# A change to a kernel

A Trainium2 kernel in raw Bass. Each change is traced through the code before it is run; then its result is given, and at the end why.

## The inputs

From the reference program:

~~~python
D_MODEL = 1024
BATCH = 1
SEQ = 512
DEPTH = 2
GRID_W = 64
CTX_LEN = 256
N_MIXERS = 3
HEAD_DIM = 64
ROPE_BASE = 10000.0
ROPE_PAIRS_PER_AXIS = HEAD_DIM // 4
Q_BLOCK = 128
NORM_EPS = 1e-6
NEG_INF = -1e30
DIFF_HEADS = D_MODEL // (2 * HEAD_DIM)
NA_HEADS = D_MODEL // HEAD_DIM
NA_KH_MAX = 8
NA_KW = 16
SWA_HEADS = D_MODEL // HEAD_DIM
SWA_KV_HEADS = SWA_HEADS // 4
SWA_WINDOW = 128
D_FF = 2816
CONV_W = 3
N_LAYERS_A = (DEPTH + N_MIXERS - 1) // N_MIXERS
N_LAYERS_B = (DEPTH + N_MIXERS - 2) // N_MIXERS
N_LAYERS_C = (DEPTH + N_MIXERS - 3) // N_MIXERS
DEPTH_2 = 1
CHUNK = 64
F_TINY = 1e-30
DN_HEADS = 4
DN_DK = 128
DN_DV = 128
DN_QK = DN_HEADS * DN_DK
DN_V = DN_HEADS * DN_DV
CONV_K = 3
HG_HEADS = 4
HG_DK = 128
HG_DV = 128
HG_K = HG_HEADS * HG_DK
HG_V = HG_HEADS * HG_DV
N_GROUPS = 4
EXPERTS_PER_GROUP = 8
N_EXPERTS = N_GROUPS * EXPERTS_PER_GROUP
TOP_K_IN_GROUP = 2
D_EXPERT = D_MODEL // 2
MOE_BLOCK = 128
N_IN = sum(IN_SIZES)
F32 = jnp.float32
def setup_inputs(seed=0):
    out = dict(first_inputs(seed))
    for name, value in second_inputs(seed + 1).items():
        if name != "x":
            out[name + "_2"] = value
    return out
def setup_inputs(seed=0):
    import zlib
    import numpy as np
    out = dict(_drawn_inputs(seed))
    spreads = {}
    factors = {'ffn_conv_b': 2.927,
     'ctx_2': 6.583,
     'c_ctx_2': 8.0,
     'b_ada_2': 2.958,
     'g_mix_2': 7.435,
     'g_ffn_2': 4.584,
     'g_final_2': 7.38,
     'dn_norm_g_2': 8.0,
     'hg_norm_g_2': 8.0,
     'b_router_grp_2': 37.717,
     'b_router_exp_2': 43.872}
    for name, (base, spread) in spreads.items():
        noise = np.random.default_rng([zlib.crc32(name.encode()), seed]).standard_normal(out[name].shape)
        drawn = base * np.exp(spread * noise) if base else spread * noise
        out[name] = jnp.asarray(drawn.astype(out[name].dtype))
    for name, factor in factors.items():
        out[name] = (out[name] * factor).astype(out[name].dtype)
    return out
~~~

## The kernel

This version passes the check below. Parts that the changes do not touch are left out, as marked.

~~~python
from contextlib import ExitStack, contextmanager
import concourse.bass as bass
import numpy as np
from concourse import mybir
from concourse.alu_op_type import AluOpType as ALU
ACT = mybir.ActivationFunctionType
F32 = mybir.dt.float32
FR = mybir.dt.float32r
U32 = mybir.dt.uint32
I32 = mybir.dt.int32
AX_X = mybir.AxisListType.X
P = 128
D = 1024
KD = D // P
TX, TC = 512, 256
TT = TX + TC
NTX, NTC = TX // P, TC // P
NT = NTX + NTC
# ... lines 19 to 29 left out
HEADS = 4
# ... lines 31 to 39 left out
LEVELS = 7
# ... lines 41 to 81 left out
ADA_FIRST = 2 * KD
# ... lines 83 to 123 left out
        at, k = CONST[name]
# ... lines 125 to 144 left out
    def sem(self, name):
        self.n += 1
        self.fresh.append(self.nc.alloc_semaphore(f"{name}_{self.n}"))
        return self.fresh[-1]
    def sb(self, ctx, name, shape, dt=F32):
        self.n += 1
        t = ctx.enter_context(self.nc.sbuf_tensor(f"{name}_{self.n}", shape, dt))
        self.place[t.name] = self.nc.sbuf_base - 4 * int(np.prod(shape[1:]))
        return t
# ... lines 154 to 165 left out
    def ps(self, ctx, name, shape, dt=F32):
# ... lines 167 to 169 left out
        at, k = CONST[name]
        return self.consts[:, at:at + k]
    def vec(self, name, i=0, k=None):
        at, n = VECS[name]
        return self.vecs[:, at + i:at + i + (n if k is None else k)]
    def row(self, name):
        at, k = ROWS[name]
# ... lines 177 to 187 left out
def at(i, k=1):
    return bass.ds(i, k)
def products(nc, out, left, right, start, stop):
    nc.tensor.matmul(out, left[0], right[0], start=start, stop=False)
    nc.tensor.matmul(out, left[0], right[1], start=False, stop=False)
    return nc.tensor.matmul(out, left[1], right[0], start=False, stop=stop)
def lo_of(engine, lo, value, hi):
    return engine.tensor_tensor(lo, value, hi.bitcast(F32), ALU.subtract)
def ada(K, w, vecs, x, also, pair):
# ... lines 197 to 199 left out
    U = 4
    ident = K.const("ident")
# ... lines 202 to 209 left out
        turned = K.ps(ctx, "ada_turned", [P, ADA_FIRST, 4])
# ... lines 211 to 213 left out
        vecs_full, siluc, laid, columns, also_loaded = (K.sem("ada_" + n) for n in ("vecs", "siluc", "laid", "columns", "also"))
# ... lines 215 to 293 left out
        self.K, self.ring, self.weights, self.segments = K, ring, weights, segments
# ... lines 295 to 297 left out
        spare = [room[:, n, :] for n in range(4, NT)] if room is not None else []
# ... lines 299 to 329 left out
        self.done = min(self.done + n, self.count)
# ... lines 331 to 337 left out
def norm(K, src, dst, weight, scale_at, shift_at, mod=True):
    nc = K.nc
    T = TX
    ones, ident = K.const("ones"), K.const("ident")
# ... lines 342 to 347 left out
        sq, summed, inv, root, scaled, done = (
            K.sem("norm_" + n) for n in ("sq", "summed", "inv", "root", "scaled", "done"))
# ... lines 350 to 392 left out
    def __init__(self, K, ctx, tok, totals, weight=None, room=None, extra=0):
        self.K, self.tok, self.totals, self.weight, self.extra = K, tok, totals, weight, extra
# ... lines 395 to 407 left out
        last = nc.scalar.activation(self.sums[:, 0:self.tok] if n == 0 else self.room[n % 2][0], x, ACT.Square)
# ... lines 409 to 417 left out
        last = nc.vector.tensor_tensor(sums, sums, self.room[n % 2][0], ALU.add)
# ... lines 419 to 429 left out
        last = total(0, self.sums, self.tok + self.extra)
# ... lines 431 to 434 left out
        last = total(512, final[0], self.tok)
# ... lines 436 to 440 left out
        n, own = (self.tok + self.extra) // P, self.tok // P
# ... lines 442 to 451 left out
        last = nc.vector.reciprocal(inv[:, 0:n], ms[:, 0:n])
# ... lines 453 to 471 left out
    def __init__(self, K, ctx, weight, scale_at, shift_at, ctx_tokens, by_column=False, column=None, before=None, later=False):
        self.K, self.weight, self.scale_at, self.shift_at = K, weight, scale_at, shift_at
        self.by_column, self.column, self.before = by_column, column or (lambda t: t), before
# ... lines 475 to 479 left out
        self.hi = K.sb(ctx, "normed_hi", [P, KD, self.T], FR)
        self.lo = K.lo(self.h)
# ... lines 482 to 488 left out
            last = self.K.nc.tensor.matmul(spread[:, t * P:(t + 1) * P], one.broadcast_to([P, P]), self.K.const("ident"),
                                           start=True, stop=True)
# ... lines 491 to 542 left out
        self.K, self.sources = K, sources
# ... lines 544 to 570 left out
    def high(self, act):
        for u in range(len(self.sources)):
            act.wait_ge(self.full[u], 16 * self.halves[u])
            self.K.nc.scalar.copy(self.hi[u][:], self.raw[u][:]).then_inc(self.hi_done[u], 1)
# ... lines 575 to 578 left out
    def lower(self, dve):
        for u in range(len(self.sources)):
            dve.wait_ge(self.hi_done[u], 1)
            lo_of(self.K.nc.vector, self.lo[u][:], self.raw[u][:], self.hi[u][:])
# ... lines 583 to 638 left out
        self.K, self.slots = K, slots
        self.raw, self.hi, self.lo = (tiles[0].raw + tiles[1].raw, tiles[0].hi + tiles[1].hi, tiles[0].lo + tiles[1].lo)
# ... lines 641 to 650 left out
    def high(self, act, n):
        u = self.slots[n]
        act.wait_ge(self.full[u], 16 * self.loads(n))
        self.K.nc.scalar.copy(self.hi[u][:], self.raw[u][:]).then_inc(self.high_done[u], 1)
# ... lines 655 to 667 left out
    def multiply(self, pe, acc, chunks, ready, right, parts, between=None):
# ... lines 669 to 686 left out
def normed_features(K, first, w, columns, tok, evac, pair, extra, wrap, following=None, aside=None, room=None, also=()):
# ... lines 688 to 753 left out
        self.K, self.qk = K, qk
# ... lines 755 to 757 left out
        self.turn = K.rotary[:, 2 * TX:2 * TX + P]
# ... lines 759 to 763 left out
        part = self.qk[:, n, 0:TX]
# ... lines 765 to 767 left out
        acc, part, tt = self.acc[:, n % 2, :], self.qk[:, n, 0:TX], self.K.nc.vector.tensor_tensor
# ... lines 769 to 889 left out
def residual(K, src, w, gate_at, tok, early, extra, following=None):
# ... lines 891 to 894 left out
        hi = K.sb(ctx, "res_hi", [P, KD, tok], FR)
        lo = K.lo(src)
# ... lines 897 to 945 left out
def ffn(K, first, w_up, w_down, counts, taps, bias, gate_at, tok, aside, urgent, both, following, context=None, after=None):
# ... lines 947 to 960 left out
        own = K.sb(ctx, "up_w", [P, KD, 2, P])
# ... lines 962 to 1188 left out
def head_norm(K, src, chunks, tok, dst, a, eps, gain, sums=None):
    nc = K.nc
    parts = ((0, TX), (TX, TT)) if tok == TT else ((0, tok),)
    pick, ident = K.const("pick"), K.const("ident")
# ... lines 1193 to 1204 left out
        sq_full, summed, inv, root, split, spread_full, done = (
            K.sem("hn_" + n) for n in ("sq", "summed", "inv", "root", "split", "spread", "done"))
# ... lines 1207 to 1261 left out
def differential(K, q, k, v, o, rs, following):
# ... lines 1263 to 1265 left out
    ident = K.const("ident")
    with ExitStack() as ctx:
# ... lines 1268 to 1270 left out
        inv, part = (K.sb(ctx, n, [P, 2]) for n in ("inv", "part"))
        lam = K.sb(ctx, "lam", [P, 1])
        S = K.ps(ctx, "scores", [P, 2, 3 * 512])
        R = K.ps(ctx, "turned", [P, 2, 512])
# ... lines 1275 to 1303 left out
            def turn(g):
                pe.wait_ge(a_ready, g + 1)
                for kt in range(0 if g % NT < NTX else NTX, NT):
                    last = nc.tensor.transpose(R[:, kt // 3, kt % 3 * P:(kt % 3 + 1) * P], prob[:, g % 2, 0, kt * P:(kt + 1) * P], ident)
                last.then_inc(t_ready, 1)
# ... lines 1309 to 1362 left out
        def _(act):
# ... lines 1364 to 1368 left out
            def exps(g):
# ... lines 1370 to 1386 left out
            def outputs(g):
                hh, qt = divmod(g, NT)
                act.wait_ge(t_ready, g + 2)
                nc.scalar.copy(o[:, hh, qt * P:(qt + 1) * P], R[:, 0, 3 * P:4 * P]).then_inc(t_out, 1)
# ... lines 1391 to 1400 left out
def neighbourhood(K, q, k, v, o, bias, bias_rows, following):
# ... lines 1402 to 1404 left out
    ident = K.const("ident")
    window = K.const("window").unsqueeze(1).broadcast_to([P, NSLOT, GRID_W])
    with ExitStack() as ctx:
# ... lines 1408 to 1412 left out
        S = K.ps(ctx, "scores", [P, 2, 3 * 512])
        R = K.ps(ctx, "turned", [P, 2, 512])
        first_half, s_ready, biased, m_ready, e_done, w_ready, x_ready, x_out, o_done = (
            K.sem("nat_" + n) for n in ("first_half", "scores", "biased", "max", "exp", "weights", "values", "values_out", "done"))
        turned = [K.sem("nat_turned") for _ in range(3)]
        turned_out = [K.sem("nat_turned_out") for _ in range(3)]
# ... lines 1419 to 1432 left out
        def _(pe):
            def scores(g):
# ... lines 1435 to 1438 left out
                low, high = (q[64 * j:64 * j + 64, hh, qt * P:(qt + 1) * P] for j in range(2))
# ... lines 1440 to 1444 left out
            def turn(g, i):
                pe.wait_ge(e_done, g + 1)
                if i == 0 and g >= 1:
                    pe.wait_ge(turned_out[2], g)
                elif i == 1 and g >= 1:
                    pe.wait_ge(x_out, g)
                elif i == 2:
                    pe.wait_ge(turned_out[0], g + 1)
                for c in range(4):
                    j, kt = divmod(4 * i + c, NT)
                    last = nc.tensor.transpose(R[:, i % 2, c * P:(c + 1) * P], prob[:, g % 2, j, kt * P:(kt + 1) * P], ident)
                last.then_inc(turned[i], 1)
# ... lines 1457 to 1480 left out
        def _(dve):
# ... lines 1482 to 1508 left out
            def outputs(g):
                hh, qt = divmod(g, NTX)
                dve.wait_ge(x_out, g + 1)
                nc.vector.tensor_tensor(o[:, hh, qt * P:(qt + 1) * P], both_parts[:, g % 2, P:2 * P], both_parts[:, g % 2, 0:P],
                                        ALU.mult).then_inc(o_done, 1)
# ... lines 1514 to 1525 left out
        def _(act):
            def exps(g):
# ... lines 1528 to 1558 left out
def first_block(K, io):
    nc = K.nc
    for i in range(2):
        kind = "a" if i == 0 else "b"
        tok = TT if i == 0 else TX
        K.mod = K.mods[:, i]
        w, wo = io[kind + "_wqkv"][0], io[kind + "_wo"][0]
        with ExitStack() as ctx:
            v = K.sb(ctx, "v", [P, NT, D])
            if i == 0:
# ... lines 1569 to 1572 left out
                qk = K.sb(ctx, "qk", [P, 2 * KD, TT])
# ... lines 1574 to 1622 left out
def dn_inputs(K, first, w, dst, masks, pair):
# ... lines 1624 to 1628 left out
    with ExitStack() as ctx:
        own = Ahead(K, ctx, "dni", [P, KD, P], None, None)
# ... lines 1631 to 1690 left out
def dn_gates(K, h, w, beta, g):
    nc = K.nc
    with ExitStack() as ctx:
# ... lines 1694 to 1702 left out
        w_full, w_split, summed, biased, exped, done = (
            K.sem("ba_" + n) for n in ("w", "split", "summed", "biased", "exped", "done"))
# ... lines 1705 to 1709 left out
        def _(pe):
# ... lines 1711 to 1716 left out
            for t in range(NT):
                last = nc.tensor.transpose(acc[:, t, :], rows[:, t * P:(t + 1) * P], K.const("ident")[0:16, 0:16])
            last.then_inc(summed, 1)
        @block.vector
        def _(dve):
# ... lines 1722 to 1728 left out
            nc.vector.tensor_copy(beta[:], acc[:, :, 0:8])
            nc.vector.tensor_tensor(y[:], acc[:, :, 8:16], K.row("dt_bias").unsqueeze(1).broadcast_to([P, NT, 8]), ALU.add)
# ... lines 1731 to 1735 left out
            nc.vector.scalar_tensor_tensor(g[:], l[:], -1.0, rate[:].unsqueeze(1).broadcast_to([P, NT, 8]),
# ... lines 1737 to 1739 left out
        def _(act):
            act.wait_ge(biased, 1)
            nc.scalar.activation(e[:], e[:], ACT.Exp)
            nc.scalar.activation(rate[:], K.row("a_log"), ACT.Exp)
# ... lines 1744 to 1746 left out
            act.sem_inc(exped, 1)
            nc.scalar.activation(beta[:], beta[:], ACT.Sigmoid).then_inc(done, 1)
            act.wait_ge(done, 1)
def steps_of(d):
    c = list(range(NTX, NT)) + list(range(NTX)) if d == 0 else list(range(NT - 1, NTX - 1, -1)) + list(range(NTX - 1, -1, -1))
    return c
def last_of(d):
    return P - 1 if d == 0 else 0
def across(t, lev, lo, hi):
    s, size = 1 << lev, NT * P
    spread = t[:, 0:2 * (size + s)].rearrange("p (h x) -> p h x", h=2)[:, :, 0:size]
    blocks = spread.rearrange("p h (b g t) -> p h b g t", g=2, t=s)[:, :, lo * P // (2 * s):hi * P // (2 * s), 0, :]
    return blocks.rearrange("p h b t -> p b h t")
def paired(t, lev):
    return t.rearrange("p (b h t) -> p b h t", h=2, t=1 << lev)
def deltanet(K, qkv, beta, g, o, following):
    nc = K.nc
# ... lines 1764 to 1783 stand in the diff
        T_all, U_all = whole(T), whole(U)
        qe, att = (K.sb(ctx, "dn_" + n, [P, 2, NTX, P]) for n in ("qe", "att"))
        S = K.sb(ctx, "dn_S", [P, 2, 2, P])
        vn = K.sb(ctx, "dn_vn", [P, 2, 2, P])
# ... lines 1788 to 1803 stand in the diff
            for rows, first in ((K.x_rows, 0), (K.y_rows, NE)):
                for b in range(first, NE + NOVER):
                    sp.dma_start(rows[b * MB:(b + 1) * MB, :].rearrange("p (s n) -> p s n", n=256),
                                 zero[0:MB].unsqueeze(1).broadcast_to([MB, D // 256, 256])).then_inc(K.x_zeroed, 16)
            following.load(sp)
            sp.wait_ge(K.x_zeroed, 16 * K.n_zeroing)
# ... lines 1810 to 1824 stand in the diff
                            pool.wait_ge(u_done, it * UNITS + (n - 2) * 2 + q + 1)
                        nc.gpsimd.tensor_tensor(AL[:, n % 2, own, :], AT[:, own, :],
# ... lines 1827 to 1887 stand in the diff
                def second_products(lev, q):
                    n = lev * 2 + q
                    pe.wait_ge(p_out, it * TURNS + n - 1)
                    pe.wait_ge(v_out, it * TURNS + n - 1)
                    if lev < LEVELS - 1:
                        for c in range(HALF * q, HALF * (q + 1)):
                            last = nc.tensor.matmul(B[:, 2 + q, c % HALF * P:(c % HALF + 1) * P], V[:, c, :], Pm[:, c, :], start=True, stop=True)
                        last.then_inc(x_ready, 1)
                    for c in range(HALF * q, HALF * (q + 1)):
                        out = B[:, 4 + q, c % HALF * P:(c % HALF + 1) * P]
                        last = nc.tensor.matmul(out, Pm[:, c, :], V[:, c, :], start=True, stop=True)
                    last.then_inc(y_ready, 1)
                for lev in range(LEVELS):
                    for q in range(2):
                        first_product(lev, q)
                    if lev >= 1:
                        for q in range(2):
# ... lines 1905 to 1965 stand in the diff
                    act.wait_ge(u_done, it * UNITS + n - 1)
                    nc.scalar.copy(paired(V[:, own, :].rearrange("p s i -> p (s i)"), lev),
                                   across(U, lev, HALF * q, HALF * (q + 1))).then_inc(v_out, 1)
# ... lines 1969 to 2040 stand in the diff
                                nc.vector.tensor_copy(S[:, d, 1, :], B[:, 5 + d, 0:P]).then_inc(s_done[d], 1)
                            else:
# ... lines 2043 to 2057 stand in the diff
    wv = w.rearrange("(c p) n -> p c n", p=P)
    unit = float(2.0 ** LN_SHIFT)
    with ExitStack() as ctx:
        wt, wh, wl = early.raw, early.hi, early.lo
        lb, oml = K.lb, K.sb(ctx, "oml", [P, HEADS * P])
        low = [fi[:, :, (GATES + u) * G:(GATES + u + 1) * G] for u in range(2)]
        acc = K.ps(ctx, "gr_acc", [P, NT, 512])
        w_full, w_hi, w_split = ([K.sem("gr_" + n) for _ in range(2)] for n in ("w_full", "w_hi", "w_split"))
        acc_full, acc_free = ([K.sem("gr_" + n) for _ in range(NT)] for n in ("acc_full", "acc_free"))
        zeroed, ones, bound, sig, shifted, logs, unshifted = (
            K.sem("gr_" + n) for n in ("zeroed", "ones", "bound", "sig", "shifted", "logs", "unshifted"))
        block = ctx.enter_context(K.block())
        def columns(g):
            return slice(g * G, (g + 1) * G)
        def bounds(t, g):
            return t[:, g % 2 * G:(g % 2 + 1) * G].unsqueeze(1).broadcast_to([P, NT, G])
# ... lines 2074 to 2091 left out
        def _(act):
            act.wait_ge(zeroed, 1)
            nc.scalar.activation(lb[:], lb[:], ACT.Exp).then_inc(ones, 1)
            for g in range(GROUPS):
                for t in range(NT):
                    act.wait_ge(acc_full[t], g + 1)
                    if g < GATES:
                        nc.scalar.activation(kk[:, t, columns(g)], acc[:, t, 0:G], ACT.Sigmoid, scale=-1.0)
                        nc.scalar.activation(fi[:, t, columns(g)], acc[:, t, 0:G], ACT.Sigmoid).then_inc(acc_free[t], 1)
                    else:
                        if t == 0:
                            act.wait_ge(unshifted, g - 1)
                        nc.scalar.copy(fi[:, t, columns(g)], acc[:, t, 0:G]).then_inc(acc_free[t], 1)
                if g < GATES:
                    act.drain()
                    act.sem_inc(sig, 1)
                if 1 <= g <= GATES:
                    act.wait_ge(shifted, g)
                    nc.scalar.activation(fi[:, :, columns(g - 1)], fi[:, :, columns(g - 1)], ACT.Ln).then_inc(logs, 1)
        @block.vector
        def _(dve):
# ... lines 2113 to 2118 left out
            nc.vector.tensor_tensor(lb[:], K.lb, K.lb, ALU.subtract).then_inc(zeroed, 1)
            dve.wait_ge(ones, 1)
# ... lines 2121 to 2124 left out
            nc.vector.tensor_tensor(lb[:], lb[:], lb[:], ALU.subtract)
# ... lines 2126 to 2128 left out
            dve.sem_inc(bound, 1)
            def unshift(g):
                dve.wait_ge(logs, g + 1)
                nc.vector.scalar_tensor_tensor(fi[:, :, columns(g)], low[g % 2], -LN_SHIFT * float(np.log(2.0)) / unit,
                                               fi[:, :, columns(g)], ALU.mult, ALU.add).then_inc(unshifted, 1)
            for g in range(GATES):
                f = fi[:, :, columns(g)]
# ... lines 2136 to 2152 left out
        def _(pool):
            pool.wait_ge(bound, 1)
            for g in range(GATES):
                pool.wait_ge(sig, g + 1)
                nc.gpsimd.tensor_tensor(kk[:, :, columns(g)], kk[:, :, columns(g)], bounds(oml, g), ALU.mult)
# ... lines 2158 to 2163 left out
def hgrn(K, q, fi, kk, o, tables, next_columns):
    nc = K.nc
    NS = 2 * NT
    UNITS = 1 + LEVELS
    EARLY = 4
    PASSES = 2 * NTX
    ident = K.const("ident")
    strict = K.const("strict").rearrange("p (d i) -> p d i", d=2)
    masks = K.folded.bitcast(U32)
    with ExitStack() as ctx:
        ekd, kd = (K.sb(ctx, "hg_" + n, [P, NS, P]) for n in ("ekd", "kd"))
        kT = K.sb(ctx, "hg_kT", [P, 2 * TX + P])
        ks = K.sb(ctx, "hg_ksum", [P, TX])
        qe = K.sb(ctx, "hg_qe", [P, 2, TX])
        att = K.sb(ctx, "hg_att", [P, NTX, P])
# ... lines 2179 to 2181 left out
        S = ekd[:].rearrange("p (d t) i -> p d t i", d=2)
        decays = [e[:, 0:EARLY * 2 * TX].rearrange("p (n d x) -> p n d x", n=EARLY, d=2) for e in E]
        egc = decays[1][:, EARLY - 1]
        B = K.ps(ctx, "hg_banks", [P, 8, 512])
        span = lambda lo, n: B[:, lo:lo + n, :].rearrange("p b n -> p (b n)").rearrange("p (s i) -> p s i", i=P)
        sums, ekd_ready, weighed, kt_ready, k_summed, ctx_ready, ctx_out = (
            K.sem("hg_" + n) for n in ("sums", "ekd", "weighed", "kt", "k_summed", "ctx", "ctx_out"))
        e_full, e_out, kl_ready, ql_ready, a_ready, a_out = (
            K.sem("hg_" + n) for n in ("e_full", "e_out", "kl", "ql", "att", "att_out"))
        ds_ready, states, qe_ready, o_ready, o_out = (K.sem("hg_" + n) for n in ("ds", "states", "qe", "o", "o_out"))
# ... lines 2192 to 2194 left out
        following = Ahead(K, None, "feat", [P, KD, P], *next_columns, places=((top - 2 * size, top - size), (free, free + size)))
        incl = K.incl.rearrange("p (d i) -> p d i", d=2)
        block = ctx.enter_context(K.block())
        def column(t, c, h):
            return t[:, c, h * P:(h + 1) * P]
        @block.sync
        def _(sp):
            for part in range(2):
                own = slice(part * EARLY * P, (part + 1) * EARLY * P)
# ... lines 2204 to 2319 left out
        def _(dve):
# ... lines 2321 to 2325 left out
            for it in range(HEADS):
# ... lines 2327 to 2333 left out
                for lev in range(LEVELS):
                    part, s = lev // EARLY, 1 << lev
# ... lines 2336 to 2390 left out
def merge(K, h, w_in, dn, w_dn, hg, w_hg, m, following):
# ... lines 2392 to 2394 left out
    src = (dn, hg)
# ... lines 2396 to 2475 left out
def moe(K, h, w_router, w_experts, x_rows, y_rows, gate, dest, blocks, raw, sc):
    nc = K.nc
    ident = K.const("ident")
    low = [K.lo(t) for t in raw]
    with ExitStack() as ctx:
        w_full, logits, shifted, exps, shifted2, exps2, assigned, counts, be_ready, bp_ready, dest_ready, turned, rows_out, routed = (
# ... lines 2482 to 2737 left out
            def turn(it, u):
                pe.wait_ge(x_full[u], it * 16 + 16)
                pe.sem_inc(x_seen, 1)
                for c in range(KD):
                    last = nc.tensor.transpose(xt[:, c, 0:MB], xr[u][:, c * P:(c + 1) * P], ident[0:MB, 0:MB])
                last.then_inc(x_turned, 1)
# ... lines 2744 to 2950 left out
    ident = K.const("ident")
# ... lines 2952 to 2956 left out
        summed, turned, out = (K.sem("cmb_" + n) for n in ("summed", "turned", "out"))
# ... lines 2958 to 2989 left out
    K.mod = K.mods[:, 2]
# ... lines 2991 to 2995 left out
        K.folded = masks[:, 0:LEVELS * P].rearrange("p (n i) -> p n i", n=LEVELS)
        K.lb = masks[:, LEVELS * P:LEVELS * P + HEADS * P]
        K.incl = masks[:, LEVELS * P + HEADS * P:]
# ... lines 2999 to 3022 left out
        hi, lo = K.sb(ctx, "branches_hi", [P, 2 * HEADS, TX], FR), K.lo(o)
# ... lines 3024 to 3058 left out
        K = Core(nc)
        K.x = K.sb(whole, "x", [P, KD, TT])
        K.consts = K.sb(whole, "consts", [P, N_CONST])
        K.vecs = K.sb(whole, "vecs", [P, N_VEC])
        K.rows = K.sb(whole, "rows", [P, N_ROW])
        K.cond = K.sb(whole, "cond", [P, 4 * KD])
        K.mods = K.sb(whole, "mods", [P, 3, 2, 48])
        K.roots = K.sb(whole, "roots", [P, NT + 2 * NTX])
        K.c_rows = io["c_rows"]
        K.subln = K.sb(whole, "subln", [P, 1])
        K.x_rows = nc.dram_tensor("x_rows", (NSL, D), F32, kind="Internal").ap()
        K.y_rows = nc.dram_tensor("y_rows", (NSL, D), F32, kind="Internal").ap()
        K.x_zeroed = nc.alloc_semaphore("x_rows_zeroed")
# ... lines 3072 to 3131 left out
~~~

## The check

Each version is built for the chip and then run in the instruction-level simulator with its race detector on. The run must end, and the outputs must be finite and agree with the reference within bounds. A version can fail by a data race, a semaphore race, a deadlock, NaN or inf, wrong values, a read of memory that it has not written, or a refusal by the build. The simulator fills memory that was never written with NaN and refuses most reads of bytes that still belong to an earlier tile.

## Change 1, to the kernel above

~~~diff
--- before.py
+++ after.py
@@ -1764,20 +1764,23 @@
     NS = 2 * NT
     UNITS, HALF = LEVELS * 2, NT // 2
     TURNS = UNITS - 2
+    BANKS, SLICES = 3, 4
     ident = K.const("ident")
     incl = K.incl.rearrange("p (d i) -> p d i", d=2)
     strict = K.const("strict").rearrange("p (d i) -> p d i", d=2).bitcast(U32)
     turned = lambda s: (1 - s // NT) * NT + s % NT
-    def last_column(t, d):
-        return t[:, d * NT:(d + 1) * NT, last_of(d)]
+    chunks = lambda t: t.rearrange("p (c i) -> p c i", i=P)
+    q_of = lambda it: chunks(qkv[:, it, 0:TX])
+    k_of = lambda it: chunks(qkv[:, it + HEADS, :])
+    v_of = lambda it: chunks(qkv[:, it + 2 * HEADS, :])
     with ExitStack() as ctx:
-        qs = K.sb(ctx, "dn_q", [P, NTX, P])
-        ks, vs, kt, vt = (K.sb(ctx, "dn_" + n, [P, NT, P]) for n in ("k", "v", "kt", "vt"))
-        gh, bh, gcol, ecol, edl, bk = (K.sb(ctx, "dn_" + n, [P, NS]) for n in ("gh", "bh", "gcol", "ecol", "edl", "bk"))
-        gx, bx, dt, egc, AT, Pm, Kb = (
-            K.sb(ctx, "dn_" + n, [P, NS, P]) for n in ("gx", "bx", "dt", "egc", "AT", "Pm", "Kb"))
+        kv = K.sb(ctx, "dn_kv", [P, NS, P])
+        kt, vt = kv[:, 0:NT, :], kv[:, NT:NS, :]
+        gcol, ecol, edl, bk = (K.sb(ctx, "dn_" + n, [P, NS]) for n in ("gcol", "ecol", "edl", "bk"))
+        Vb, Kd, dt, egc, AT, Pm, Kb = (
+            K.sb(ctx, "dn_" + n, [P, NS, P]) for n in ("Vb", "Kd", "dt", "egc", "AT", "Pm", "Kb"))
         T, U = (K.sb(ctx, "dn_" + n, [P, NS * P + P]) for n in "TU")
-        Vb, Kd, wT = gx, bx, Pm
+        wT = Pm
         AL = K.sb(ctx, "dn_AL", [P, 2, NT, P])
         V = K.sb(ctx, "dn_V", [P, NT, P])
         whole = lambda t: t[:, 0:NS * P].rearrange("p (s i) -> p s i", i=P)
@@ -1788,16 +1791,24 @@
         B = K.ps(ctx, "dn_banks", [P, 8, 512])
         three = B[:, 0:3, :].rearrange("p b n -> p (b n)").rearrange("p (s i) -> p s i", s=NS)
         gram = B[:, 4:6, :].rearrange("p b n -> p (b n)")[:, 0:NT * P].rearrange("p (c i) -> p c i", c=NT)
-        vturn = B[:, 6:8, :].rearrange("p b n -> p (b n)")[:, 0:NT * P].rearrange("p (c i) -> p c i", c=NT)
         qk = B[:, 6, :].rearrange("p (c i) -> p c i", c=NTX)
-        staged, gc_ready, dt_ready, exps, tm_ready, tm_out, gram_ready, beta_ready, a_built = (
-            K.sem("dn_" + n) for n in ("staged", "gc", "dt", "exps", "turned", "turned_out", "gram", "beta", "a_built"))
-        al_ready, p_ready, p_out, x_ready, y_ready, t_done, u_done, v_out, kv_ready, w_ready, w_out, head_done = (
-            K.sem("dn_" + n) for n in ("al", "p", "p_out", "x", "y", "t_done", "u_done", "v_out", "kv", "w", "w_out", "head_done"))
+        spare = B[:, 7, :].rearrange("p (c i) -> p c i", c=SLICES)
+        gc_ready, dt_ready, exps, small, tm_ready, tm_out, gram_ready, beta_ready, a_built = (
+            K.sem("dn_" + n) for n in ("gc", "dt", "exps", "small", "turned", "turned_out", "gram", "beta", "a_built"))
+        first_al, al_ready, p_ready, p_out, x_ready, y_ready, t_done, u_done, v_out, kv_ready, w_ready, w_out, t_one, u_one = (
+            K.sem("dn_" + n) for n in ("first_al", "al", "p", "p_out", "x", "y", "t_done", "u_done", "v_out", "kv", "w", "w_out",
+                                       "t_one", "u_one"))
         vn_ready, vn_out, ds_ready, s_done, o_ready, o_out = (
             [K.sem(f"dn_{n}{d}") for d in range(2)] for n in ("vn", "vn_out", "ds", "s_done", "o", "o_out"))
         zero, zero_ready = K.sb(ctx, "dn_zero", [P, 256]), K.sem("dn_zero")
         block = ctx.enter_context(K.block())
+        def bank(b):
+            return slice(SLICES * b, SLICES * (b + 1))
+        def column(t, it, s):
+            d, c = divmod(s, NT)
+            return t[:, c, it + d * HEADS:it + d * HEADS + 1]
+        def columns(t, it, d):
+            return t[:, :, it + d * HEADS]
         @block.sync
         def _(sp):
             sp.wait_ge(zero_ready, 1)
@@ -1810,15 +1821,9 @@
         @block.gpsimd
         def _(pool):
             nc.gpsimd.memset(zero[:], 0.0).then_inc(zero_ready, 1)
-            with pool.Fori(0, HEADS) as it:
-                pool.wait_ge(head_done, it + 1)
-                for d in range(2):
-                    nc.gpsimd.tensor_copy(gh[:, d * NT:(d + 1) * NT].unsqueeze(2), g[:, :, at(it + d * HEADS)])
-                    nc.gpsimd.tensor_copy(bh[:, d * NT:(d + 1) * NT].unsqueeze(2), beta[:, :, at(it + d * HEADS)])
-                pool.drain()
-                pool.sem_inc(staged, 1)
+            for it in range(HEADS):
                 pool.wait_ge(a_built, it + 1)
-                for n in range(LEVELS):
+                for n in range(1, LEVELS):
                     for q in range(2):
                         own = slice(HALF * q, HALF * (q + 1))
                         if n >= 2:
@@ -1827,61 +1832,69 @@
                                                 K.folded[:, n, :].unsqueeze(1).broadcast_to([P, HALF, P]),
                                                 ALU.mult).then_inc(al_ready, 1)
                     if n == 2:
-                        pool.wait_ge(exps, it + 1)
-                        pool.wait_ge(tm_out, it + 1)
-                        nc.gpsimd.tensor_tensor(bk[:], bh[:], ecol[:], ALU.mult)
+                        pool.wait_ge(small, it + 1)
+                        pool.wait_ge(tm_out, (it + 1) * BANKS)
+                        for d in range(2):
+                            own = slice(d * NT, (d + 1) * NT)
+                            nc.gpsimd.tensor_tensor(bk[:, own], columns(beta, it, d), ecol[:, own], ALU.mult)
                     if n in (2, 3):
-                        own = slice((n - 2) * NT, (n - 1) * NT)
-                        nc.gpsimd.tensor_tensor(Vb[:, own, :], vt[:], bh[:, own].unsqueeze(2).broadcast_to([P, NT, P]), ALU.mult)
-                        nc.gpsimd.tensor_tensor(Kd[:, own, :], kt[:], edl[:, own].unsqueeze(2).broadcast_to([P, NT, P]), ALU.mult)
+                        d = n - 2
+                        own = slice(d * NT, (d + 1) * NT)
+                        nc.gpsimd.tensor_tensor(Vb[:, own, :], vt, columns(beta, it, d).unsqueeze(2).broadcast_to([P, NT, P]), ALU.mult)
+                        nc.gpsimd.tensor_tensor(Kd[:, own, :], kt, edl[:, own].unsqueeze(2).broadcast_to([P, NT, P]), ALU.mult)
                     if n == 4:
                         for d in range(2):
-                            nc.gpsimd.tensor_tensor(qe[:, d], qs[:], egc[:, d * NT:d * NT + NTX, :], ALU.mult)
+                            nc.gpsimd.tensor_tensor(qe[:, d], q_of(it), egc[:, d * NT:d * NT + NTX, :], ALU.mult)
                     if n in (5, 6):
                         own = slice((n - 5) * NT, (n - 4) * NT)
-                        nc.gpsimd.tensor_tensor(Kb[:, own, :], kt[:], bk[:, own].unsqueeze(2).broadcast_to([P, NT, P]), ALU.mult)
+                        nc.gpsimd.tensor_tensor(Kb[:, own, :], kt, bk[:, own].unsqueeze(2).broadcast_to([P, NT, P]), ALU.mult)
                 pool.drain()
                 pool.sem_inc(kv_ready, 1)
         @block.tensor
         def _(pe):
-            pe.sem_inc(head_done, 1)
-            with pe.Fori(0, HEADS) as it:
-                pe.wait_ge(staged, it * 3 + 3)
+            def turn(it, r):
+                if it * BANKS + r >= 1:
+                    pe.wait_ge(tm_out, it * BANKS + r)
+                for n in range(SLICES):
+                    i = SLICES * r + n
+                    src = k_of(it)[:, i, :] if i < NT else v_of(it)[:, i - NT, :]
+                    last = nc.tensor.transpose(spare[:, n, :], src, ident)
+                last.then_inc(tm_ready, 1)
+            for it in range(HEADS):
+                turn(it, 0)
                 for d in range(2):
-                    pe.wait_ge(o_out[d], it * NTX + 1)
-                    pe.wait_ge(vn_out[d], it * NT + 1)
-                    pe.wait_ge(s_done[d], it * (NT - 1) + 1)
+                    if it >= 1:
+                        pe.wait_ge(o_out[d], it * NTX)
+                        pe.wait_ge(vn_out[d], it * NT)
+                        pe.wait_ge(s_done[d], it * (NT - 1))
                 for s in range(NS):
-                    nc.tensor.matmul(three[:, s, :], gx[:, s, :], incl[:, s // NT, :], start=True, stop=True)
+                    nc.tensor.matmul(three[:, s, :], column(g, it, s).broadcast_to([P, P]), incl[:, s // NT, :], start=True, stop=True)
                 for d in range(2):
-                    last = nc.tensor.matmul(B[:, 3, d * NT:(d + 1) * NT], incl[:, d, :], gh[:, d * NT:(d + 1) * NT],
-                                            start=True, stop=True)
+                    last = nc.tensor.matmul(B[:, 3, d * NT:(d + 1) * NT], incl[:, d, :], columns(g, it, d), start=True, stop=True)
                 last.then_inc(gc_ready, 1)
                 for c in range(NT):
-                    nc.tensor.transpose(gram[:, c, :], ks[:, c, :], ident)
-                for c in range(NT):
-                    last = nc.tensor.transpose(vturn[:, c, :], vs[:, c, :], ident)
-                last.then_inc(tm_ready, 1)
-                pe.wait_ge(tm_out, it + 1)
-                for c in range(NT):
-                    nc.tensor.matmul(gram[:, c, :], ks[:, c, :], ks[:, c, :], start=True, stop=True)
+                    nc.tensor.matmul(gram[:, c, :], k_of(it)[:, c, :], k_of(it)[:, c, :], start=True, stop=True)
                 for c in range(NTX):
-                    last = nc.tensor.matmul(qk[:, c, :], ks[:, c, :], qs[:, c, :], start=True, stop=True)
+                    last = nc.tensor.matmul(qk[:, c, :], k_of(it)[:, c, :], q_of(it)[:, c, :], start=True, stop=True)
                 last.then_inc(gram_ready, 1)
-                pe.wait_ge(exps, it + 1)
-                for s in range(NS):
-                    last = nc.tensor.matmul(three[:, s, :], bx[:, s, :], ident, start=True, stop=True)
-                last.then_inc(beta_ready, 1)
-                pe.wait_ge(a_built, it + 1)
+                turn(it, 1)
+                for b in range(BANKS):
+                    pe.wait_ge(exps, it * BANKS + b + 1)
+                    for s in range(SLICES * b, SLICES * (b + 1)):
+                        last = nc.tensor.matmul(three[:, s, :], column(beta, it, s).broadcast_to([P, P]), ident, start=True, stop=True)
+                    last.then_inc(beta_ready, 1)
+                turn(it, 2)
                 def first_product(lev, q):
                     n = lev * 2 + q
-                    pe.wait_ge(al_ready, it * UNITS + n + 1)
-                    if lev >= 1:
+                    if lev == 0:
+                        pe.wait_ge(first_al, it * 2 + q + 1)
+                    else:
+                        pe.wait_ge(al_ready, it * TURNS + n - 1)
                         pe.wait_ge(t_done, it * TURNS + n - 1)
                     for c in range(HALF * q, HALF * (q + 1)):
                         out, left = B[:, q, c % HALF * P:(c % HALF + 1) * P], AL[:, lev % 2, c, :]
                         if lev == 0:
-                            last = nc.tensor.matmul(out, left, ident, start=True, stop=True)
+                            last = nc.tensor.transpose(out, left, ident)
                         else:
                             last = nc.tensor.matmul(paired(out, lev), left, across(T, lev, c, c + 1), start=True, stop=True)
                     last.then_inc(p_ready, 1)
@@ -1905,61 +1918,71 @@
                             second_products(lev, q)
                 pe.wait_ge(u_done, it * UNITS + UNITS)
                 pe.wait_ge(kv_ready, it + 1)
+                def fresh_values(st):
+                    for d in range(2):
+                        s = d * NT + steps_of(d)[st]
+                        if st >= 1:
+                            pe.wait_ge(vn_out[d], it * NT + st)
+                        last = nc.tensor.matmul(B[:, 3 + d, 0:P], U_all[:, turned(s), :], Vb[:, s, :], start=True, stop=(st == 0))
+                        if st == 0:
+                            last.then_inc(vn_ready[d], 1)
+                def less_state(st):
+                    for d in range(2):
+                        s = d * NT + steps_of(d)[st]
+                        pe.wait_ge(s_done[d], it * (NT - 1) + st)
+                        nc.tensor.matmul(B[:, 3 + d, 0:P], wT[:, s, :], S[:, d, st % 2, :], start=False, stop=True).then_inc(vn_ready[d], 1)
+                fresh_values(0)
                 for s in range(NS):
                     last = nc.tensor.matmul(three[:, s, :], Kb[:, s, :], U_all[:, turned(s), :], start=True, stop=True)
                 last.then_inc(w_ready, 1)
-                pe.wait_ge(w_out, it + 1)
                 for st in range(NT):
+                    if st >= 1:
+                        if st == 1:
+                            pe.wait_ge(w_out, it + 1)
+                        less_state(st)
+                    for d in range(2):
+                        s = d * NT + steps_of(d)[st]
+                        pe.wait_ge(vn_out[d], it * NT + st + 1)
+                        if st < NT - 1:
+                            nc.tensor.matmul(B[:, 5 + d, 0:P], Kd[:, s, :], vn[:, d, st % 2, :], start=True, stop=True).then_inc(ds_ready[d], 1)
+                    if st + 1 < NT:
+                        fresh_values(st + 1)
                     for d in range(2):
                         c = steps_of(d)[st]
-                        s = d * NT + c
-                        pe.wait_ge(vn_out[d], it * NT + st + 1)
-                        last = nc.tensor.matmul(B[:, 3 + d, 0:P], U_all[:, turned(s), :], Vb[:, s, :], start=True, stop=(st == 0))
-                        if st > 0:
-                            pe.wait_ge(s_done[d], it * (NT - 1) + st + 1)
-                            last = nc.tensor.matmul(B[:, 3 + d, 0:P], wT[:, s, :], S[:, d, st % 2, :], start=False, stop=True)
-                        last.then_inc(vn_ready[d], 1)
-                    for d in range(2):
-                        c = steps_of(d)[st]
-                        s = d * NT + c
-                        pe.wait_ge(vn_out[d], it * NT + st + 2)
-                        if st < NT - 1:
-                            nc.tensor.matmul(B[:, 5 + d, 0:P], Kd[:, s, :], vn[:, d, st % 2, :],
-                                             start=True, stop=True).then_inc(ds_ready[d], 1)
                         if c < NTX:
-                            k = st - NTC
-                            pe.wait_ge(o_out[d], it * NTX + k + 1)
+                            if st > NTC:
+                                pe.wait_ge(o_out[d], it * NTX + st - NTC)
                             nc.tensor.matmul(B[:, d, 0:P], S[:, d, st % 2, :], qe[:, d, c, :], start=True, stop=False)
-                            last = nc.tensor.matmul(B[:, d, 0:P], vn[:, d, st % 2, :], att[:, d, c, :],
-                                                    start=False, stop=True)
+                            last = nc.tensor.matmul(B[:, d, 0:P], vn[:, d, st % 2, :], att[:, d, c, :], start=False, stop=True)
                             last.then_inc(o_ready[d], 1)
-                nc.tensor.matmul(B[:, 7, 0:P], ident, ident, start=True, stop=True).then_inc(head_done, 1)
         @block.scalar
         def _(act):
-            for d in range(2):
-                act.sem_inc(vn_out[d], 1)
-            with act.Fori(0, HEADS) as it:
-                act.wait_ge(head_done, it + 1)
-                nc.scalar.copy(vs[:], qkv[:, at(it + 2 * HEADS), :].rearrange("p o (c i) -> p (o c) i", i=P))
-                nc.scalar.copy(qs[:], qkv[:, at(it), 0:TX].rearrange("p o (c i) -> p (o c) i", i=P))
-                for d in range(2):
-                    nc.scalar.copy(bx[:, d * NT:(d + 1) * NT, :], beta[:, :, at(it + d * HEADS)].broadcast_to([P, NT, P]))
-                act.drain()
-                act.sem_inc(staged, 1)
-                for t in (T_all, U_all):
-                    nc.scalar.copy(t, ident.unsqueeze(1).broadcast_to([P, NS, P]))
-                act.wait_ge(tm_ready, it + 1)
-                nc.scalar.copy(kt[:], gram)
-                nc.scalar.copy(vt[:], vturn)
-                act.drain()
-                act.sem_inc(tm_out, 1)
-                act.wait_ge(dt_ready, it + 1)
-                nc.scalar.activation(egc[:], three, ACT.Exp)
-                nc.scalar.activation(dt[:], dt[:], ACT.Exp)
+            def take_turned(it, r):
+                act.wait_ge(tm_ready, it * BANKS + r + 1)
+                nc.scalar.copy(kv[:, bank(r), :], spare).then_inc(tm_out, 1)
+            def ones(it, t, done):
+                if it >= 1:
+                    for d in range(2):
+                        act.wait_ge(o_ready[d], it * NTX)
+                nc.scalar.copy(t, ident.unsqueeze(1).broadcast_to([P, NS, P])).then_inc(done, 1)
+            for it in range(HEADS):
+                ones(it, T_all, t_one)
+                take_turned(it, 0)
+                for b in range(BANKS):
+                    act.wait_ge(dt_ready, it * BANKS + b + 1)
+                    nc.scalar.activation(dt[:, bank(b), :], dt[:, bank(b), :], ACT.Exp)
+                    nc.scalar.activation(egc[:, bank(b), :], three[:, bank(b), :], ACT.Exp)
+                    act.drain()
+                    act.sem_inc(exps, 1)
+                take_turned(it, 1)
                 nc.scalar.activation(ecol[:], gcol[:], ACT.Exp)
                 nc.scalar.activation(edl[:], edl[:], ACT.Exp)
                 act.drain()
-                act.sem_inc(exps, 1)
+                act.sem_inc(small, 1)
+                ones(it, U_all, u_one)
+                take_turned(it, 2)
+                if it == HEADS - 1:
+                    following.high(act)
                 for n in range(2, UNITS):
                     lev, q = divmod(n, 2)
                     own = slice(HALF * q, HALF * (q + 1))
@@ -1969,72 +1992,87 @@
                     act.wait_ge(p_ready, it * UNITS + n + 1)
                     nc.scalar.copy(Pm[:, own, :],
                                    B[:, q, 0:HALF * P].rearrange("p (s i) -> p s i", i=P)).then_inc(p_out, 1)
-                act.wait_ge(w_ready, it + 1)
-                nc.scalar.mul(wT[:], three, -1.0).then_inc(w_out, 1)
                 for st in range(NT):
                     for d in range(2):
                         act.wait_ge(vn_ready[d], it * NT + st + 1)
                         nc.scalar.copy(vn[:, d, st % 2, :], B[:, 3 + d, 0:P]).then_inc(vn_out[d], 1)
-            following.high(act)
+                    if st == 0:
+                        act.wait_ge(w_ready, it + 1)
+                        nc.scalar.mul(wT[:], three, -1.0).then_inc(w_out, 1)
         @block.vector
         def _(dve):
-            for d in range(2):
-                dve.sem_inc(s_done[d], 1)
-                dve.sem_inc(o_out[d], 1)
-            with dve.Fori(0, HEADS) as it:
-                dve.wait_ge(head_done, it + 1)
-                nc.vector.tensor_copy(ks[:], qkv[:, at(it + HEADS), :].rearrange("p o (c i) -> p (o c) i", i=P))
-                for d in range(2):
-                    nc.vector.tensor_copy(gx[:, d * NT:(d + 1) * NT, :], g[:, :, at(it + d * HEADS)].broadcast_to([P, NT, P]))
-                dve.drain()
-                dve.sem_inc(staged, 1)
+            for it in range(HEADS):
                 dve.wait_ge(gc_ready, it + 1)
                 nc.vector.tensor_copy(gcol[:], B[:, 3, 0:NS])
                 dve.drain()
-                for s in range(NS):
-                    nc.vector.tensor_scalar(dt[:, s, :], three[:, s, :], gcol[:, s:s + 1], 0.0, ALU.subtract, ALU.min)
-                for d in range(2):
-                    nc.vector.tensor_tensor(edl[:, d * NT:(d + 1) * NT], last_column(three, d), gcol[:, d * NT:(d + 1) * NT], ALU.subtract)
-                dve.drain()
-                dve.sem_inc(dt_ready, 1)
-                dve.wait_ge(exps, it + 1)
+                for b in range(BANKS):
+                    for d in range(2):
+                        lo, hi = max(SLICES * b, d * NT), min(SLICES * (b + 1), (d + 1) * NT)
+                        if lo < hi:
+                            nc.vector.tensor_tensor(edl[:, lo:hi], three[:, lo:hi, last_of(d)], gcol[:, lo:hi], ALU.subtract)
+                    for s in range(SLICES * b, SLICES * (b + 1)):
+                        last = nc.vector.tensor_scalar(dt[:, s, :], three[:, s, :], gcol[:, s:s + 1], 0.0, ALU.subtract, ALU.min)
+                    last.then_inc(dt_ready, 1)
                 dve.wait_ge(gram_ready, it + 1)
                 for d in range(2):
                     own = slice(d * NT, (d + 1) * NT)
+                    dve.wait_ge(exps, it * BANKS + d + 2)
                     nc.vector.tensor_tensor(AT[:, own, :], dt[:, own, :], gram, ALU.mult)
                 dve.drain()
-                dve.wait_ge(beta_ready, it + 1)
-                nc.vector.tensor_tensor(AT[:], AT[:], three, ALU.mult)
+                for d in range(2):
+                    own = slice(d * NT, (d + 1) * NT)
+                    dve.wait_ge(beta_ready, it * BANKS + d + 2)
+                    nc.vector.tensor_tensor(AT[:, own, :], AT[:, own, :], three[:, own, :], ALU.mult)
                 dve.drain()
                 nc.vector.copy_predicated(AT[:, 0:NT, :], strict[:, 1, :].unsqueeze(1).broadcast_to([P, NT, P]), AT[:, NT:NS, :])
                 dve.drain()
                 dve.sem_inc(a_built, 1)
-                for d in range(2):
-                    nc.vector.tensor_tensor(att[:, d], dt[:, d * NT:d * NT + NTX, :], qk, ALU.mult)
-                dve.drain()
-                for d in range(2):
-                    nc.vector.tensor_tensor(att[:, d], att[:, d], incl[:, d, :].unsqueeze(1).broadcast_to([P, NTX, P]), ALU.mult)
+                for q in range(2):
+                    own = slice(HALF * q, HALF * (q + 1))
+                    nc.vector.tensor_tensor(AL[:, 0, own, :], AT[:, own, :], K.folded[:, 0, :].unsqueeze(1).broadcast_to([P, HALF, P]),
+                                            ALU.mult).then_inc(first_al, 1)
+                dve.wait_ge(t_one, it + 1)
+                dve.wait_ge(u_one, it + 1)
+                dve.wait_ge(first_al, it * 2 + 2)
                 for n in range(UNITS):
                     lev, q = divmod(n, 2)
                     lo, hi = HALF * q, HALF * (q + 1)
                     t, u = across(T, lev, lo, hi), across(U, lev, lo, hi)
                     if lev == 0:
+                        nc.vector.tensor_tensor(u, u, paired(AL[:, 0, lo:hi, :].rearrange("p s i -> p (s i)"), lev),
+                                                ALU.subtract).then_inc(u_done, 1)
                         dve.wait_ge(p_ready, it * UNITS + n + 1)
                         nc.vector.tensor_tensor(t, t, paired(B[:, q, 0:HALF * P], lev), ALU.subtract).then_inc(t_done, 1)
-                        nc.vector.tensor_tensor(u, u, paired(AL[:, 0, lo:hi, :].rearrange("p s i -> p (s i)"), lev),
-                                                ALU.subtract).then_inc(u_done, 1)
                     else:
                         if lev < LEVELS - 1:
                             dve.wait_ge(x_ready, it * (TURNS - 2) + n - 1)
                             nc.vector.tensor_tensor(t, t, paired(B[:, 2 + q, 0:HALF * P], lev), ALU.subtract).then_inc(t_done, 1)
                         dve.wait_ge(y_ready, it * TURNS + n - 1)
                         nc.vector.tensor_tensor(u, u, paired(B[:, 4 + q, 0:HALF * P], lev), ALU.subtract).then_inc(u_done, 1)
+                    if n in (3, 5):
+                        d = (n - 3) // 2
+                        nc.vector.tensor_tensor(att[:, d], dt[:, d * NT:d * NT + NTX, :], qk, ALU.mult)
+                        dve.drain()
+                    if n in (7, 9):
+                        d = (n - 7) // 2
+                        nc.vector.tensor_tensor(att[:, d], att[:, d], incl[:, d, :].unsqueeze(1).broadcast_to([P, NTX, P]), ALU.mult)
+                    if n == 11 and it == HEADS - 1:
+                        following.lower(dve)
+                def outputs(st):
+                    for d in range(2):
+                        c = steps_of(d)[st]
+                        if c < NTX:
+                            dve.wait_ge(o_ready[d], it * NTX + st - NTC + 1)
+                            part = o[:, it, c * P:(c + 1) * P]
+                            if st < NTC + NTX // 2:
+                                nc.vector.tensor_copy(part, B[:, d, 0:P]).then_inc(o_out[d], 1)
+                            else:
+                                nc.vector.tensor_tensor(part, part, B[:, d, 0:P], ALU.add).then_inc(o_out[d], 1)
                 for st in range(NT):
                     if st == NTC + NTX // 2:
                         dve.drain()
                     for d in range(2):
-                        c = steps_of(d)[st]
-                        s = d * NT + c
+                        s = d * NT + steps_of(d)[st]
                         if st < NT - 1:
                             dve.wait_ge(ds_ready[d], it * (NT - 1) + st + 1)
                             if st == 0:
@@ -2043,15 +2081,7 @@
                                 nc.vector.scalar_tensor_tensor(
                                     S[:, d, 1 - st % 2, :], S[:, d, st % 2, :], egc[:, s, last_of(d):last_of(d) + 1],
                                     B[:, 5 + d, 0:P], ALU.mult, ALU.add).then_inc(s_done[d], 1)
-                        if c < NTX:
-                            k = st - NTC
-                            dve.wait_ge(o_ready[d], it * NTX + k + 1)
-                            part = o[:, at(it), c * P:(c + 1) * P]
-                            if st < NTC + NTX // 2:
-                                nc.vector.tensor_copy(part, B[:, d:d + 1, 0:P]).then_inc(o_out[d], 1)
-                            else:
-                                nc.vector.tensor_tensor(part, part, B[:, d:d + 1, 0:P], ALU.add).then_inc(o_out[d], 1)
-            following.lower(dve)
+                    outputs(st)
 def gated_rows(K, h, w, fi, kk, early):
     nc = K.nc
     G, GATES, GROUPS = 256, 4, 6
~~~

### Trace

1. Hunks in order.
 - Setup: `qs, ks, vs, gh, bh, gx, bx` go. `kv` [P,12,128] holds `kt` and `vt`. `BANKS, SLICES = 3, 4`. `spare` is PSUM bank 7. New semaphores are `small`, `first_al`, `t_one`, `u_one`; `staged` and `head_done` are removed.
 - Pool: static loop, mask products only for levels 1..6, a new wait on `small` and a new count in the wait on `tm_out`.
 - PE: transposes in three batches through bank 7, broadcast columns as stationary operands, `fresh_values`/`less_state` split.
 - ACT: per-bank exps, `ones` for T and U, `wT` after the first `vn` copy, `following.high` moved earlier.
 - DVE: per-bank `dt`, level-0 `AL`, U update before T at level 0, `att` inside the unit loop, `outputs`, `following.lower` moved earlier.

2. Space and operands. Seven [P,6 or 4,128] copies and two [P,12,128] tiles are replaced by aliases and one `kv`, so SBUF use falls. `column(g, it, s).broadcast_to([P, P])` is an fp32 [P,1] read with step 0. The unchanged `one.broadcast_to([P, P])` already feeds a matmul this way. With it as stationary, out[m,n] = sum g[k]·incl[k,n], the value the `gx` copy gave. Pool operands (`vt`, `q_of(it)`, `columns(beta, ...)`) are all SBUF.

3. Transposes. `turn(it, r)` writes bank 7, four slices, 2 KiB. It waits `tm_out` ≥ it*3+r; ACT copies at `tm_ready` ≥ it*3+r+1. For head 0, turn 0 has no wait, turn 1 waits 1, turn 2 waits 2; head 1 turn 0 waits 3. Slices 0..5 are k and 6..11 v, as in `kv`. Could `kv` be overwritten while Pool still reads it? PE passes `kv_ready` ≥ it+1 before the next head's turn 0, so no.

4. Per-bank pipeline in `three`. DVE reads bank b for `edl` and `dt`, then increments `dt_ready` to it*3+b+1. ACT then reads bank b while DVE works in b+1, so no bank is shared. PE writes beta to bank b after `exps` it*3+b+1, which follows an ACT drain. DVE reads slices 0..5 (banks 0,1) after `beta_ready` it*3+2, and 6..11 (banks 1,2) after it*3+3, so PE's write of bank 2 misses DVE's first read. `dt` slices 0..5 need `exps` 2, and the wait is `d + 2`. Those counts agree.

5. Head turnover. PE waits `o_out` it*4, `vn_out` it*6 and `s_done` it*5 before writing banks 0-5. Bank 2's last reader is the ACT `wT` multiply, issued before later `vn` copies that `vn_out` covers. `ones` waits `o_ready` it*4 for both directions; every PE read of T and U precedes those increments in matmul order.

6. Removed Pool level 0. `al_ready` now counts 12 per head. `first_product` waits it*TURNS+n-1: n=2 gives 1, n=13 gives 12. Correct. Level 0 waits `first_al` it*2+q+1, written by DVE.

7. Who frees `AL` slot 0? Pool's n=2 writes `AL[:, n % 2, own, :]`, slot 0, after `pool.wait_ge(u_done, it * UNITS + (n - 2) * 2 + q + 1)`. For head 0, q=0 that is `u_done` ≥ 1. Level 0's PE reader is `nc.tensor.transpose(out, left, ident)` with `left` = `AL[:, 0, c, :]`, finished at `p_ready` 1. In the old order DVE waited `p_ready` n+1 first, then updated T, then U with `u_done`; so `u_done` 1 implied PE had read the slot. The new order issues the U update with `.then_inc(u_done, 1)` and only afterwards `dve.wait_ge(p_ready, it * UNITS + n + 1)`.

8. Does another line close this? Before `u_done` 1, DVE has passed `t_one`, `u_one` and `first_al` 2. `first_al` is DVE's own. `u_one` is incremented by ACT before `take_turned(it, 2)`, so it says nothing about PE having finished turn 2, which precedes the level-0 transposes. Pool itself has waited only `a_built`; its `small` and `tm_out` waits stand after both n=2 products in program order. So nothing orders PE's reads of `AL[:, 0, 0:3, :]` before Pool's write. For q=1, `u_done` 2 follows `p_ready` 1 only, while PE's reads of slices 3..5 end at `p_ready` 2. Same hole. In time, Pool first does two n=1 products, so the overlap may not occur physically; the ordering is still missing.

9. Later levels. For n=3, `u_done` 3 follows `y_ready` 1, and PE issues level 1's first products before its second products, so slot 1 is free. Only level 0 lost its guard.

10. Recurrence. `fresh_values(0)` writes banks 3,4 after `u_done` 14, so DVE's last x and y reads are over. `less_state(st)` waits `s_done` it*5+st; st=1 gets the first S. Bank 3+d is reused after `vn_out` it*6+st. Other matmuls between the start and stop halves target banks 5,6 and 0,1, so the open groups keep their bits. `w_out` is awaited at st=1, before banks 0,1 are rewritten at st=2. S slots: the DVE write at st follows `ds_ready`, which follows PE's reads at st-1.

11. `att` and waits for ever. `qk` in bank 6 is read at n=3 and 5, before `u_done` 14 lets PE write bank 6. The n=7 and n=9 products follow those of n=3 and n=5 past a drain. PE's turn 1 needs ACT's first copy; ACT's `exps` need only `gc_ready` work; turn 2 needs ACT's second copy, which needs turn 1. No cycle appears. Nothing is concluded from the bodies of `following.high`/`lower`.

12. Weighing. Values and counts come out right elsewhere. The fault met first is the level-0 swap: `u_done` no longer implies that PE has read `AL` slot 0, and Pool overwrites it on that count, in head 0 already. A detector that asks for ordering should report Pool's write against PE's read; only one looking at physical overlap could let it through. The forecast is a data race.

Verdict before the run: it fails with a data race (chance of passing: 12 in 100).

### Result

The version failed with a data race.

~~~text
RaceCondition: Single-core race (core 0)
WRITE(dn_AL_699) without proper synchronization with prior op READ(dn_AL_699) which is PE instruction #10395, but this WRITE is only synchronized with PE instructions through #10390.
Prior Instruction I-15032 :  PE Matmult wait:S[dn_first_al_715]>=1 out=[dt.float32@dn_banks_705_set:[[4096, 128], [1, 128]]] in=[dt.float32@consts_2_set:[[636, 128], [1, 128]], dt.float32@dn_AL_699_set:[[1536, 128], [1, 128]]] start_tensor_calc=True stop_tensor_calc=True is_transpose=True tile_size=(128, 128) tile_position=(0, 0) 
Current Instruction I-14832 :  PL TensorTensor wait:S[dn_u_done_722]>=1 out=[dt.float32@dn_AL_699_set:[[1536, 128], [1, 384]]] in=[dt.float32@dn_AT_694_set:[[1536, 128], [1, 384]], dt.float32@level_594_set+256:[[1664, 128], [0, 3], [1, 128]]] op=AluOpType.mult  update:S[dn_al_716]++1
~~~

## Trying a fix

Steps 7 and 8 found it: the write waiting for `dn_u_done` >= 1 is Pool's n=2 product, and PE #10395 is a level-0 transpose of `dn_AL` slot 0. Pool needs `p_ready` for PE's read besides `u_done` for DVE's read; waiting there keeps the U-first order.

~~~diff
--- before.py
+++ after.py
@@ -1828,4 +1828,5 @@
                         own = slice(HALF * q, HALF * (q + 1))
                         if n >= 2:
+                            pool.wait_ge(p_ready, it * UNITS + (n - 2) * 2 + q + 1)
                             pool.wait_ge(u_done, it * UNITS + (n - 2) * 2 + q + 1)
                         nc.gpsimd.tensor_tensor(AL[:, n % 2, own, :], AT[:, own, :],
~~~

For n=2 the new counts are 1 and 2 in head 0, the ends of PE's reads of slices 0..2 and 3..5; `p_ready` rises 14 per head, so `it * UNITS` fits. PE's level 0 needs `first_al` and the turns, none of which waits for Pool's n=2 product, so no cycle is added. For n of 3 and more the wait is already implied. The remaining risk is a second ordering fault hidden by the first, likely only around left-out lines. Chance of passing: 84 in 100.

The patched version passed the check.

The run confirms that the added `p_ready` wait cures the race within the simulator; the patched version was not run on a chip. The wait is needed only at n=2: from n=3 on, `u_done` already follows PE's first product, so the wait there is redundant but adds no new order. The U-first order stays. What goes is Pool's n=2 write ahead of PE's level-0 reads, which was never safe.

## Why change 1 failed

The deciding rule comes from the code: a reused slot needs a semaphore path from every reader on another engine to the next writer. Before the change, DVE's `p_ready` wait stood in front of its level-0 `u_done` increment, so one count carried both PE's read and DVE's own. The Trainium skill's page "Trainium Architecture — The Big Picture" says that engines run in parallel and synchronise only through semaphores, so a chip has the same gap. Whether the accesses would meet behind Pool's two n=1 products is not run.

The trace in hindsight. The forecast was right. Steps 7 and 8 decided it, with the same engines, slot and count as the message. Step 2 is false in "Seven [P,6 or 4,128] copies and two [P,12,128] tiles are replaced": five go (`qs`, `ks`, `vs`, `kt`, `vt`), while `gx` and `bx` only become `Vb` and `Kd`. That is 28 slices out and 12 in, so space still falls. Step 10 is false in "target banks 5,6 and 0,1": between the `fresh_values(st + 1)` call and its `less_state` only banks 0 and 1 are written, because the bank 5,6 matmul comes before. Its conclusion stands. Step 12's doubt about whether the checker asks for ordering or physical overlap is settled: it asked for synchronisation. The patched version passed, so the first fault hid no second one that the check finds.

To carry over. When two updates on one engine swap places around a wait, list every other engine that waits on the increment that moved ahead, and check whether it relied on that wait to learn that a third engine had finished reading or writing memory that it touches next.
